# Final prompt-output stores: tiles 5 to 7 written by indexed scatter that skips the rows of the three held blocks

A Trainium2 kernel in raw Bass, reviewed for correctness before it was run.

## The reference

~~~python
import jax, jax.numpy as jnp
from jax import lax
import numpy as np
D_MODEL = 1024
BATCH = 1
SEQ = 1024
DEPTH = 1
DEC_BATCH = 8
DEC_SEQ = 1
PAST_LEN = 8192
PAGE_SIZE = 128
EPS = 1e-6
POOL_GROUPS = 4
POOL_IN = D_MODEL // 2
POOL_GC = POOL_IN // POOL_GROUPS
POOL_OUT_GC = D_MODEL // POOL_GROUPS
POOL_WINDOWS = (2, 4, 8, 16)
POOL_HIST = max(POOL_WINDOWS) - 1
RET_HEADS = 4
RET_DK = D_MODEL // 8
RET_DV = D_MODEL // RET_HEADS
RET_CHUNK = 128
ROPE_BASE = 10000.0
N_GROUPS = 4
EXPERTS_PER_GROUP = 8
N_EXPERTS = N_GROUPS * EXPERTS_PER_GROUP
TOP_K_EXPERT = 2
D_EXPERT = D_MODEL // 4
MOE_BLOCK = 128
QK_W = RET_HEADS * RET_DK
V_W = RET_HEADS * RET_DV
IN_SPLITS = (POOL_IN, POOL_IN + QK_W, POOL_IN + 2 * QK_W, POOL_IN + 2 * QK_W + V_W, POOL_IN + 2 * QK_W + V_W + D_MODEL)
IN_WIDTH = POOL_IN + 2 * QK_W + V_W + 2 * D_MODEL
kernel_name = 'hybrid_pool_retention_hmoe_step'
def rmsnorm(x, g):
    xf = x.astype(jnp.float32)
    inv = lax.rsqrt(jnp.mean(xf * xf, axis=-1, keepdims=True) + EPS)
    return (xf * inv * g.astype(jnp.float32)).astype(x.dtype)
def rotary(x, pos):
    half = x.shape[-1] // 2
    freqs = ROPE_BASE ** (-jnp.arange(half, dtype=jnp.float32) / half)
    ang = pos[:, None] * freqs[None, :]
    cos = jnp.cos(ang)[None, :, None, :]
    sin = jnp.sin(ang)[None, :, None, :]
    x1, x2 = x[..., :half], x[..., half:]
    return jnp.concatenate([x1 * cos - x2 * sin, x1 * sin + x2 * cos], axis=-1)
def pool_mixer(u, hist, hist_valid, w_pool, pool_scale):
    B, L, _ = u.shape
    full = jnp.concatenate([hist.astype(u.dtype), u], axis=1)
    valid = jnp.concatenate([hist_valid.astype(jnp.float32), jnp.ones((L,), jnp.float32)])
    cs = jnp.pad(jnp.cumsum(full.astype(jnp.float32), axis=1), ((0, 0), (1, 0), (0, 0)))
    cv = jnp.pad(jnp.cumsum(valid), (1, 0))
    hi = POOL_HIST + 1
    groups = []
    for g, w in enumerate(POOL_WINDOWS):
        sl = slice(g * POOL_GC, (g + 1) * POOL_GC)
        s = cs[:, hi:hi + L, sl] - cs[:, hi - w:hi - w + L, sl]
        n = cv[hi:hi + L] - cv[hi - w:hi - w + L]
        groups.append(s / n[None, :, None] - u[:, :, sl].astype(jnp.float32))
    pooled = jnp.stack(groups, axis=2)
    out = jnp.einsum('blgc,gcd->blgd', pooled, w_pool.astype(jnp.float32)).reshape(B, L, D_MODEL)
    out = out * pool_scale.astype(jnp.float32)
    new_hist = full[:, -POOL_HIST:]
    return out, new_hist
def retention(q, k, v, s0):
    B, L, H, _ = q.shape
    C = RET_CHUNK if L % RET_CHUNK == 0 else L
    n = L // C
    log_g = jnp.log(1.0 - jnp.exp2(-5.0 - jnp.arange(H, dtype=jnp.float32)))
    i = jnp.arange(C, dtype=jnp.float32)
    diff = i[:, None] - i[None, :]
    dmask = jnp.where(diff >= 0, jnp.exp(jnp.maximum(diff, 0.0)[None] * log_g[:, None, None]), 0.0)
    xi = jnp.exp((i[:, None] + 1.0) * log_g[None, :])
    zeta = jnp.exp((C - 1.0 - i)[:, None] * log_g[None, :])
    g_chunk = jnp.exp(C * log_g)
    def to_chunks(a):
        return jnp.moveaxis(a.reshape((B, n, C) + a.shape[2:]), 1, 0)
    def step(s, qkv):
        qc, kc, vc = qkv
        scores = jnp.einsum('bihk,bjhk->bhij', qc, kc) * dmask[None]
        o = (jnp.einsum('bhij,bjhv->bihv', scores, vc)
             + jnp.einsum('bihk,bhkv->bihv', qc, s) * xi[None, :, :, None])
        s = g_chunk[None, :, None, None] * s + jnp.einsum('bjhk,bjhv->bhkv', kc * zeta[None, :, :, None], vc)
        return s, o
    s_new, o = lax.scan(step, s0, (to_chunks(q), to_chunks(k), to_chunks(v)))
    o = jnp.moveaxis(o, 0, 1).reshape(B, L, H, v.shape[-1])
    return o, s_new
def head_group_norm(o, gain):
    B, L, H, DV = o.shape
    mu = jnp.mean(o, axis=-1, keepdims=True)
    var = jnp.mean(jnp.square(o - mu), axis=-1, keepdims=True)
    o = (o - mu) * lax.rsqrt(var + EPS)
    return o.reshape(B, L, H * DV) * gain.astype(jnp.float32)
def hier_moe(h, w_grp, w_exp, w1, w3, w2):
    T, D = h.shape
    logits_g = jnp.einsum('td,dg->tg', h, w_grp).astype(jnp.float32)
    p_grp = jax.nn.softmax(logits_g, axis=-1)
    g_idx = jnp.argmax(logits_g, axis=-1)
    p_g = jnp.take_along_axis(p_grp, g_idx[:, None], axis=1)[:, 0]
    logits_e = jnp.einsum('td,dge->tge', h, w_exp).astype(jnp.float32)
    le = jnp.take_along_axis(logits_e, g_idx[:, None, None], axis=1)[:, 0]
    top_v, top_i = lax.top_k(le, TOP_K_EXPERT)
    p_e = jax.nn.softmax(top_v, axis=-1)
    expert = g_idx[:, None] * EXPERTS_PER_GROUP + top_i
    weight = p_g[:, None] * p_e
    A = T * TOP_K_EXPERT
    a_exp = expert.reshape(A).astype(jnp.int32)
    a_w = weight.reshape(A)
    a_tok = jnp.repeat(jnp.arange(T, dtype=jnp.int32), TOP_K_EXPERT)
    order = jnp.argsort(a_exp)
    s_exp, s_tok, s_w = a_exp[order], a_tok[order], a_w[order]
    counts = jnp.bincount(a_exp, length=N_EXPERTS)
    padded = ((counts + MOE_BLOCK - 1) // MOE_BLOCK) * MOE_BLOCK
    pad_end = jnp.cumsum(padded)
    pad_start = pad_end - padded
    start = jnp.cumsum(counts) - counts
    slot = pad_start[s_exp] + (jnp.arange(A, dtype=jnp.int32) - start[s_exp])
    n_blocks = -(-A // MOE_BLOCK) + N_EXPERTS
    n_slots = n_blocks * MOE_BLOCK
    slot_tok = jnp.zeros((n_slots,), jnp.int32).at[slot].set(s_tok)
    slot_w = jnp.zeros((n_slots,), jnp.float32).at[slot].set(s_w)
    block_exp = jnp.minimum(jnp.searchsorted(pad_end, jnp.arange(n_blocks) * MOE_BLOCK, side='right'), N_EXPERTS - 1)
    def run_block(args):
        tok, w, e = args
        xb = h[tok]
        a = jax.nn.silu(xb @ w1[e]) * (xb @ w3[e])
        return ((a @ w2[e]).astype(jnp.float32) * w[:, None]).astype(h.dtype)
    out_blocks = lax.map(run_block, (slot_tok.reshape(n_blocks, MOE_BLOCK), slot_w.reshape(n_blocks, MOE_BLOCK), block_exp))
    return jax.ops.segment_sum(out_blocks.reshape(n_slots, D), slot_tok, num_segments=T)
def layer(x, pool_hist, pool_valid, ret_state, pos0, g_mix, w_in, w_pool, pool_scale, ret_gn, w_out, g_ffn, w_grp, w_exp, w1, w3, w2):
    B, L, _ = x.shape
    h = rmsnorm(x, g_mix)
    z = h @ w_in
    u, q, k, v, ga, gb = jnp.split(z, IN_SPLITS, axis=-1)
    pool_out, new_hist = pool_mixer(u, pool_hist, pool_valid, w_pool, pool_scale)
    pos = (pos0 + jnp.arange(L)).astype(jnp.float32)
    qf = rotary(q.astype(jnp.float32).reshape(B, L, RET_HEADS, RET_DK), pos)
    kf = rotary(k.astype(jnp.float32).reshape(B, L, RET_HEADS, RET_DK), pos) * (RET_DK ** -0.5)
    vf = v.astype(jnp.float32).reshape(B, L, RET_HEADS, RET_DV)
    ret, s_new = retention(qf, kf, vf, ret_state.astype(jnp.float32))
    ret_out = head_group_norm(ret, ret_gn)
    mixed = (jax.nn.sigmoid(ga.astype(jnp.float32)) * pool_out
             + jax.nn.sigmoid(gb.astype(jnp.float32)) * ret_out).astype(x.dtype)
    x = x + mixed @ w_out
    h2 = rmsnorm(x, g_ffn).reshape(B * L, D_MODEL)
    x = x + hier_moe(h2, w_grp, w_exp, w1, w3, w2).reshape(B, L, D_MODEL)
    return x, new_hist, s_new
def setup_inputs(seed: int = 0) -> dict:
    key = jax.random.key(seed)
    ks = jax.random.split(key, 18)
    def nrm(k, shape, scale):
        return jax.random.normal(k, shape, jnp.float32) * scale
    return {
        'x_prompt': nrm(ks[0], (BATCH, SEQ, D_MODEL), 1.0),
        'x_sample': nrm(ks[1], (DEC_BATCH, DEC_SEQ, D_MODEL), 1.0),
        'state_pool': nrm(ks[2], (DEPTH, DEC_BATCH, POOL_HIST, POOL_IN), 1.0),
        'state_ret': nrm(ks[3], (DEPTH, DEC_BATCH, RET_HEADS, RET_DK, RET_DV), 0.5),
        'g_mix': 1.0 + nrm(ks[4], (DEPTH, D_MODEL), 0.05),
        'w_in': nrm(ks[5], (DEPTH, D_MODEL, IN_WIDTH), D_MODEL ** -0.5),
        'w_pool': nrm(ks[6], (DEPTH, POOL_GROUPS, POOL_GC, POOL_OUT_GC), POOL_GC ** -0.5),
        'pool_scale': 1.0 + nrm(ks[7], (DEPTH, D_MODEL), 0.1),
        'ret_gn': 1.0 + nrm(ks[8], (DEPTH, D_MODEL), 0.05),
        'w_out': nrm(ks[9], (DEPTH, D_MODEL, D_MODEL), D_MODEL ** -0.5),
        'g_ffn': 1.0 + nrm(ks[10], (DEPTH, D_MODEL), 0.05),
        'w_grp': nrm(ks[11], (DEPTH, D_MODEL, N_GROUPS), D_MODEL ** -0.5),
        'w_exp': nrm(ks[12], (DEPTH, D_MODEL, N_GROUPS, EXPERTS_PER_GROUP), D_MODEL ** -0.5),
        'w1': nrm(ks[13], (DEPTH, N_EXPERTS, D_MODEL, D_EXPERT), D_MODEL ** -0.5),
        'w3': nrm(ks[14], (DEPTH, N_EXPERTS, D_MODEL, D_EXPERT), D_MODEL ** -0.5),
        'w2': nrm(ks[15], (DEPTH, N_EXPERTS, D_EXPERT, D_MODEL), D_EXPERT ** -0.5),
        'g_final': 1.0 + nrm(ks[16], (D_MODEL,), 0.05),
    }
def reference(x_prompt, x_sample, state_pool, state_ret, g_mix, w_in, w_pool, pool_scale, ret_gn, w_out, g_ffn, w_grp, w_exp, w1, w3, w2, g_final):
    bp = x_prompt.shape[0]
    yp, ys = x_prompt, x_sample
    pool_p, ret_p, pool_s, ret_s = [], [], [], []
    for l in range(DEPTH):
        params = (g_mix[l], w_in[l], w_pool[l], pool_scale[l], ret_gn[l], w_out[l], g_ffn[l], w_grp[l], w_exp[l], w1[l], w3[l], w2[l])
        yp, hp, sp = layer(yp, jnp.zeros((bp, POOL_HIST, POOL_IN), yp.dtype), jnp.zeros((POOL_HIST,), jnp.float32),
                           jnp.zeros((bp, RET_HEADS, RET_DK, RET_DV), jnp.float32), 0, *params)
        ys, hs, ss = layer(ys, state_pool[l], jnp.ones((POOL_HIST,), jnp.float32), state_ret[l], PAST_LEN, *params)
        pool_p.append(hp)
        ret_p.append(sp)
        pool_s.append(hs)
        ret_s.append(ss)
    y_prompt = rmsnorm(yp, g_final)
    y_sample = rmsnorm(ys, g_final)
    new_pool_prompt = jnp.stack(pool_p, axis=0)
    new_ret_prompt = jnp.stack(ret_p, axis=0)
    new_pool_sample = jnp.stack(pool_s, axis=0)
    new_ret_sample = jnp.stack(ret_s, axis=0)
    return (y_prompt, y_sample, new_pool_prompt, new_ret_prompt, new_pool_sample, new_ret_sample)
_drawn_inputs = setup_inputs
def setup_inputs(seed=0):
    import zlib
    import numpy as np
    out = dict(_drawn_inputs(seed))
    spreads = {}
    factors = {}
    for name, (base, spread) in spreads.items():
        noise = np.random.default_rng([zlib.crc32(name.encode()), seed]).standard_normal(out[name].shape)
        drawn = base * np.exp(spread * noise) if base else spread * noise
        out[name] = __import__('jax').numpy.asarray(drawn.astype(out[name].dtype))
    for name, factor in factors.items():
        out[name] = (out[name] * factor).astype(out[name].dtype)
    return out
~~~

## The kernel before

This version passed the check below.

Parts that the change does not touch are left out, as marked.

~~~python
from contextlib import ExitStack
import numpy as np
import concourse.bass as bass
from concourse import mybir
F32 = mybir.dt.float32
F32R = mybir.dt.float32r
BF16 = mybir.dt.bfloat16
I32 = mybir.dt.int32
U32 = mybir.dt.uint32
ALU = mybir.AluOpType
ACT = mybir.ActivationFunctionType
AX = mybir.AxisListType.X
P = 128
D = 1024
KT = D // P
SEQ, NB, NTOK = 1024, 8, 1032
NT = 9
CH = SEQ // P
TC = NTOK // 3
H = 4
DV = 256
EPS = 1e-6
HIST = 15
SPAN = HIST + SEQ + 16 * NB
LAST = NTOK - P
Q3 = 96
NE, EPG, FE = 32, 8, 256
SPILL = 16
HELD = 3
SR, SC = 8 * NB, D // 8
NBLK = NE + SPILL
SLOTS = 4
MAGIC = float(0x5F3759DF)
PAST = 8192
HCW = 2 * P + 16 + 8
HSTEP = 20
HS = 120 + HSTEP * KT
# ... lines 38 to 78 left out
IDENT, BEFORE, ONES, PLACE = 0, P, 2 * P, 3 * P
REV = 4 * P
THR = REV + 8
PAIR = THR + 8
LIVE = PAIR + 2 * NT
TILE = LIVE + 2 * NT
QMASK = TILE + 2 * NT
KMASK = QMASK + NB * 32
IOTA = KMASK + NB
MISC = IOTA + SPILL + 4
# ... lines 89 to 97 left out
class Steps:
    def __init__(self, eng, sem, carrier=None):
        self.eng, self.sem, self.carrier, self.base, self.n = eng, sem, carrier, 0, 0
    def do(self, ins):
        ins.then_inc(self.sem, 1)
        self.n += 1
        self.eng.wait_ge(self.sem, self.base + self.n)
        if self.carrier is not None:
            self.eng.sem_inc(self.carrier, 1)
# ... lines 107 to 115 left out
NEWTON = 5
# ... lines 117 to 124 left out
def step_kernel(nc, x_prompt, x_sample, state_pool, state_ret, g_mix, w_in, w_pool, pool_scale, ret_gn,
# ... lines 126 to 131 left out
    mixed_d = nc.dram_tensor("mixed_d", [NTOK, D], F32).ap()
    h2_d = nc.dram_tensor("h2_d", [NTOK, D], F32).ap()
    sum_d = nc.dram_tensor("sum_d", [NTOK, D], F32).ap()
    with ExitStack() as ctx:
        def sem(name):
            return ctx.enter_context(nc.semaphore(name))
        banks = [ctx.enter_context(nc.psum_tensor(f"bank{i}", [P, 512], F32)) for i in range(8)]
        base = -(-nc.sbuf_base // 32) * 32
        size = (nc.sbuf_top - base) // 32 * 32
        ctx.enter_context(nc.sbuf_tensor("arena", [P, size // 4], F32))
        whole = Region(nc, base, size)
        misc = whole.place("misc", [P, MISC], F32)
        small = whole.place("small", [P, 96], F32)
        bits = whole.place("bits", [P, 32], I32)
        at_hT = whole.at
        hT = [whole.place(n, [P, KT, NTOK], F32R) for n in ("hT_hi", "hT_lo")]
# ... lines 148 to 232 left out
        pair_w = rc.place("pair_w", [P, NT, 2], F32)
        idx_tok = rc.place("idx_tok", [P, NBLK], I32)
        idx_pair = rc.place("idx_pair", [P, NBLK], I32)
        spill = rc.place("spill", [P, 2 * SPILL + 1], I32)
        icol = [rc.place(f"icol{i}", [P, 1], I32) for i in range(2 * SLOTS)]
        slot_w = rc.place("slot_w", [P, NBLK], F32)
        w_split = rc.place("w_split", [P, 2 * NT, 3], F32)
        w_rest = rc.place("w_rest", [P, 2 * NT], F32)
        w_bf = nc.alloc_sbuf_tensor_at("w_bf", [P, 2 * NT], BF16, offset=rc.at)
        rc.at += -(-2 * NT * 2 // 32) * 32
        chosen = rc.place("chosen", [P, 2 * NT, NE], F32)
        pos = rc.place("pos", [P, 2 * NT], F32)
        both_b = nc.alloc_sbuf_tensor_at("both_b", [P, NT, NE], BF16, offset=rc.at)
# ... lines 246 to 264 left out
        ov_t8 = rs_.place("ov_t8", [P, 2 * NT, 8], F32)
        ov_vec = rs_.place("ov_vec", [P, 8, NBLK], F32)
        ov_hot = nc.alloc_sbuf_tensor_at("ov_hot", [P, 2 * NT, P], BF16, offset=rs_.at)
        rs_.at += 2 * NT * P * 2
        ov_planes = nc.alloc_sbuf_tensor_at("ov_planes", [P, 2 * NT, 6 * SPILL], BF16, offset=rs_.at)
        rs_.at += 2 * NT * 6 * SPILL * 2
        assert rs_.at <= rs_.end
        rr = Region(nc, at_rest, at_hT + 2 * KT * NTOK * 4 - at_rest)
        w13_hi = rr.place("w13_hi", [P, KT, 2, FE], F32R)
        w2_hi = rr.place("w2_hi", [P, 4, 512], F32R)
        rx = Region(nc, at_small, whole.end - at_small)
        xg = [(rx if i < SLOTS - 1 else ry).place(f"xg{i}", [P, D], F32) for i in range(SLOTS)]
        w2_hi_end = ry.place("w2_hi_end", [P, 4, 512], F32R)
        yb = [rx.place(f"y{i}", [P, D], F32) for i in range(2)]
        xT = [[rx.place(f"xT_{n}{i}", [P, KT, P], F32R) for n in ("hi", "lo")] for i in range(2)]
        aT = [[rx.place(f"aT_{n}{i}", [P, 2, P], F32R) for n in ("hi", "lo")] for i in range(2)]
        sig = [rx.place(f"sig{i}", [P, FE], F32) for i in range(2)]
        aa = [rx.place(f"a{i}", [P, FE], F32) for i in range(2)]
        assert rx.at <= rc.where["vec"], (rx.at, rc.where["vec"])
        w_planes = nc.alloc_sbuf_tensor_at("w_planes", [P, 2 * NT, 3, NE], BF16, offset=rx.where["y1"])
        gfin_b = rc.place("gfin_b", [P, D], F32)
        junk_f = rc.place("junk_f", [P, D], F32)
        no_row = rc.place("no_row", [P, 1], I32)
        most = rc.place("most", [P, 1], F32)
        idx_sample = rc.place("idx_sample", [P, HELD], I32)
        idx_past = rc.place("idx_past", [P, HELD], I32)
        assert rc.at <= whole.end
        fin = nc.alloc_sbuf_tensor_at("fin", [P, NT, D], F32, offset=at_W)
        assert at_W + NT * D * 4 <= rm.where["w2_1"]
        same_row = misc[0:SR, BEFORE:BEFORE + SR].rearrange("p (r i) -> p r i", i=8)
        row_of = misc[0:SR, BEFORE + SR:BEFORE + SR + NB]
        at_s = at_W + CH * D * 4
        fin_s = nc.alloc_sbuf_tensor_at("fin_s", [SR, SC], F32, offset=at_s)
        gfin_s = nc.alloc_sbuf_tensor_at("gfin_s", [SR, SC], F32, offset=at_s + 4 * SC)
        SS, MS, RS = 0, 9, 18
        TX = 36
        STAT, MEAN, VAR, GUESS, HALF, TMP, NOW, GCOL, EPSC, GFCOL = 48, 54, 55, 56, 57, 58, 60, 72, 80, 84
        LOGIT, TABLE, TOTAL = 0, 128, 320
        GROUP = 3 * P
        FIRST = [(j, tc) for tc in range(3) for j in range(3)]
        def group_cols(g):
            return slice(g * GROUP, min((g + 1) * GROUP, NTOK))
        def root_of_means(act, a, b):
            return act.activation(small[:, MS + a:MS + b], small[:, SS + a:SS + b], ACT.Sqrt,
                                  bias=small[:, EPSC:EPSC + 1])
        def turned(g, k):
            return banks[2 + (KT * g + k) % 6]
        ident = misc[:, IDENT:IDENT + P]
        HC0 = 2 * P + 16
        def head_tab(a, n):
# ... lines 315 to 320 left out
        const_in, turns_in, heads_in = sem("const_in"), sem("turns_in"), sem("head_tables_in")
        rows_in = [sem(f"rows_in{t}") for t in range(NT)]
        raw_in = [sem(f"raw_in{i}") for i in range(3)]
        misc_in = sem("misc_in")
# ... lines 325 to 339 left out
        sum_out = [sem(f"sum_out{i}") for i in range(2)]
        y_out, z_out = sem("y_out"), sem("z_out")
        mix_out = [sem(f"mixed_out{i}") for i in range(2)]
        by_pe = {n: sem(n) for n in (
# ... lines 344 to 351 left out
        by_dve = {n: sem(n) for n in (
# ... lines 353 to 355 left out
            "hot_done", "routed", "spill_known", "spill_hot", "spill_built", "up_lo", "down_lo", "xT_lo_ev", "a_done", "aT_lo_ev", "slot_w",
            "y_done", "z_done", "rows_known")}
        by_pool = {n: sem(n) for n in (
            "sgn_done", "sum_done", "icol_done",
            "parts_ready")}
        by_sp = {n: sem(n) for n in ("head_stored",)}
        S = {**by_pe, **by_act, **by_dve, **by_pool, **by_sp}
# ... lines 363 to 385 left out
        def slot_count(h, q):
            return 16 * (6 * h + q // 3 + 1 - 5 * (0 if isinstance(h, int) and h == 0 else 1))
        def first_raw(q):
            return raw[q] if q < 3 else raw_more[q - 3]
# ... lines 390 to 394 left out
        def first_tile(eng, t):
            eng.dma_start(xall[:, t, :], x_p[t * P:(t + 1) * P, :]).then_inc(rows_in[t], 16)
        FIRST_PIECES = [*range(6), *range(14, 18), *range(6, 14)]
        def first_at(q):
            return FIRST_PIECES.index(q)
        def is_first(t, n):
            return isinstance(t, int) and t < n
        def row_tile(buf, t):
            return buf[:, t, :] if isinstance(t, int) else buf[:, bass.ds(t, 1), :].rearrange("p a n -> p (a n)")
# ... lines 404 to 437 left out
        ROUND = 2 * SLOTS
        ROUNDS = (NE - 1) // ROUND
        def blocks(eng, step):
            for s in range(ROUND):
                step(s, s, 0)
            with eng.Fori(1, ROUNDS) as g:
                for s in range(ROUND):
                    step(ROUND * g + s, s, g)
            for s in range(NE - ROUND * ROUNDS):
                step(ROUND * ROUNDS + s, s, ROUNDS)
        def uses(s, g):
            return 2 * g + s // SLOTS + 1
        def expert_of(s, g):
            return 8 * (s % 4) + 2 * g + s // 4
        def sums_before(eng, s, g):
            eng.wait_ge(sum_out[s % 2], 16 * (ROUND // 2 * g + s // 2))
        MAIN_USES = [len(range(s, NE, SLOTS)) for s in range(SLOTS)]
        UPS, DOWNS = KT // 2, 2
# ... lines 456 to 458 left out
        def is_end(b):
            return isinstance(b, int) and b == NE - 1
        SUMS = [16 * len(range(i, NE - HELD, 2)) for i in range(2)]
        def high_of_down(b):
# ... lines 463 to 465 left out
        def down_piece(b, s, q):
            at = (slice(None), slice(None), slice(q * 512, (q + 1) * 512))
            return w2t[s][at], high_of_down(b)[:, 2 * q:2 * q + 2, :], w2_lo[s][at]
        def spill_count(eng):
            eng.wait_ge(S["spill_known"], after(1))
            return eng.value_load(spill[0:1, 2 * SPILL:2 * SPILL + 1], min_val=0, max_val=SPILL)
        def spilled(eng, step, build=None, end=None, many=None):
            with eng.If((spill_count(eng) if many is None else many) > 0):
                if build is not None:
                    build()
                eng.wait_ge(S["spill_built"], after(1))
                with eng.Fori(0, SPILL) as i:
                    live = eng.value_load(spill[0:1, bass.ds(i, 1)], min_val=0, max_val=1)
                    with eng.If(live > 0):
                        step(NE + i, i)
                    eng.nop()
                if end is not None:
                    end()
                eng.nop()
        SQ2, SQ3, ROOT2, ROOT3 = NT + 1, 2 * NT + 1, 5, 5 + NT
        SUMMED = tuple(("tile", t) for t in range(CH))
        ROWS_OF_BLOCK = tuple(("block", b) for b in range(NE - HELD, NE))
        ORDER = (*SUMMED, *ROWS_OF_BLOCK, ("samples", 0))
        SAMPLES = len(ORDER) - 1
        NORM_GROUPS = ((0, 3), (3, 5), (5, 8), (8, len(ORDER)))
        SSF, MSF, RSF, TXF = 0, 12, 24, 36
        GAINS = 16 * (1 + NB)
        def tile_of(n):
            kind, i = ORDER[n]
            return fin[:, i, :] if kind == "tile" else fin_s[:, :] if kind == "samples" else xg[i % SLOTS][:, :]
        def gain_of(n):
            return gfin_s[:, :] if n == SAMPLES else gfin_b[:, :]
        def rows_of(n):
            return slice(0, SR if n == SAMPLES else P)
        def norm_col(at, n):
            return small[rows_of(n), at + n:at + n + 1]
        def in_parts(rows):
            return rows.rearrange("r (i c) -> (r i) c", c=SC)
        def columns(t):
            return P if t < CH else 32
        def load_mixed(sp, t):
            s = t % 2
            if t >= 2:
                sp.wait_ge(S["ct_mm"], after(2 * (t - 1)))
            sp.wait_ge(mix_out[s], 16 * ((5 - s) * (H - 1) + 1) + 16 * (t // 2))
            if t == CH:
                sp.dma_start(mi[s][0:NB, :], mixed_d[SEQ:NTOK, :]).then_inc(mi_in[s], 16)
            else:
                sp.dma_start(mi[s][:, :], mixed_d[t * P:(t + 1) * P, :]).then_inc(mi_in[s], 16)
# ... lines 515 to 548 left out
        def stage_c_sp(sp):
# ... lines 550 to 553 left out
            def weights(b, s, g):
                if is_first(b, 2):
                    sp.wait_ge(S["wo_used"], after(b + 1))
                elif is_first(b, 3):
                    sp.wait_ge(S["w_mm"], after(NT))
                    sp.wait_ge(xg_in[0], 16)
                elif is_first(b, 4):
                    sp.wait_ge(S["h2_done"], after(NT))
                    sp.wait_ge(x2_out, 16 * (NT + 1))
                else:
                    sp.wait_ge(S["up_used"], after(KT * (b - SLOTS + 1)))
                    if not isinstance(b, int):
                        carried(sp, "sp")
                up_weights(sp, expert_of(s, g), s % SLOTS)
                if is_first(b, 1):
                    return
                if not is_first(b, SLOTS + 1):
                    sp.wait_ge(S["down_used"], after(4 * (b - SLOTS)))
                    if not isinstance(b, int):
                        carried(sp, "sp")
                down_weights(sp, expert_of((s - 1) % ROUND, g - (s == 0)), (s - 1) % SLOTS)
            sp.dma_start(gfin_b[:, :], g_final.unsqueeze(0).to_broadcast([P, D])).then_inc(gains_in, 16)
            blocks(sp, weights)
            sp.wait_ge(S["down_used"], after(4 * (NE - SLOTS)))
            down_weights(sp, expert_of((NE - 1) % ROUND, ROUNDS), (NE - 1) % SLOTS)
            def more(b, i):
                sp.wait_ge(S["down_used"], after(4 * b))
                carried(sp, "sp")
                e = sp.value_load(spill[0:1, bass.ds(i + SPILL, 1)], min_val=0, max_val=NE - 1)
                up_weights(sp, e, 0)
                down_weights(sp, e, 0)
            def tiles_landed():
                for t in range(CH):
                    sp.wait_ge(rows_in[t], 32)
            def tiles_again():
                sp.wait_ge(S["parts_ready"], after(1))
                sp.wait_ge(gains_in, GAINS)
                for t in range(CH):
                    sp.dma_start(fin[:, t, :], sum_d[t * P:(t + 1) * P, :]).then_inc(gains_in, 16)
            for i in range(2):
                sp.wait_ge(sum_out[i], SUMS[i])
            for t in range(CH):
                sp.dma_start(fin[:, t, :], sum_d[t * P:(t + 1) * P, :]).then_inc(rows_in[t], 16)
            for r in range(NB):
                sp.dma_start(gfin_s[8 * r:8 * r + 8, :], g_final.rearrange("(i c) -> i c", c=SC)).then_inc(gains_in, 16)
            spilled(sp, more, tiles_landed, tiles_again)
            sp.wait_ge(z_out, 16 * HELD)
            sp.dma_start(fin_s[:, :], in_parts(sum_d[SEQ:NTOK, :])).then_inc(rows_in[CH], 16)
            for t in range(CH):
                sp.wait_ge(S["y_done"], after(t + 1))
                sp.dma_start(y_prompt[0, t * P:(t + 1) * P, :], fin[:, t, :]).then_inc(y_out, 16)
            sp.wait_ge(y_out, 16 * CH)
            sp.wait_ge(S["y_done"], after(SAMPLES + 1))
            sp.dma_start(in_parts(y_sample.rearrange("b o d -> (b o) d")), fin_s[:, :]).then_inc(y_out, 16)
            sp.wait_ge(y_out, 16 * (CH + 1))
            sp.wait_ge(z_out, 16 * 2 * HELD)
        def turned_mixed(t, b):
            return banks[5 if t == 0 and b == 1 else b][:, :]
        def high_mixed(act, t):
            s = t % 2
            for b in range(2):
                act.wait_ge(S["ct_mm"], after(2 * t + b + 1))
                act.wait_ge(S["w_mm"], after(t - 1))
                act.activation(mT[s][0][:, 4 * b:4 * b + 4, :].rearrange("p k n -> p (k n)"), turned_mixed(t, b),
                               ACT.Copy).then_inc(S["m_hi"], 1)
        def stage_c_act(act):
            def x2_first_half(t):
                act.wait_ge(S["t2_mm"], after(2 * t + 1))
                act.wait_ge(S["l_mm"], after(t - 1))
                if t == 0:
                    act.wait_ge(S["sgn_done"], after(9 * H))
                m = columns(t)
                act.activation(h2T[t % 2][:, 0:4, 0:m], banks[6][:, 0:4 * m].rearrange("p (k n) -> p k n", k=4), ACT.Copy)\
                    .then_inc(S["h2a_ev"], 1)
            def mean(t):
                act.wait_ge(S["x2_done"], after(2 * t + 2))
                act.wait_ge(S["sq_done"], after(SQ2 + t))
                act.activation(junk_c[:, :], x2[:, t, :], ACT.Square, scale=D ** -0.5,
                               accum_out=small[:, SS + t:SS + t + 1]).then_inc(S["sq_done"], 1)
                act.wait_ge(S["sq_done"], after(SQ2 + t + 1))
# ... lines 634 to 643 left out
            def up_high(b, s, g, q):
                if q == 0:
                    act.wait_ge(w13_in[s % SLOTS], 32 * uses(s, g))
                if not is_first(b, 1):
                    act.wait_ge(S["up_used"], after(KT * (b - 1) + 2 * q + 2))
                whole_w, hi, _ = up_piece(s % SLOTS, q)
# ... lines 650 to 673 left out
            def y_out_of_psum(b, s2):
                if is_first(b, 1):
                    act.wait_ge(S["slot_w"], after(1))
                act.wait_ge(S["down_used"], after(4 * (b + 1)))
# ... lines 678 to 682 left out
            def y_stored(b, s, g):
                if not is_first(b, 2):
                    sums_before(act, s, g)
            def step_m(b, s, g):
# ... lines 687 to 697 left out
                for q in range(3, UPS):
                    up_high(b + 1, s + 1, g, q)
                if not is_first(b, 1):
                    y_stored(b - 1, s - 1, g)
                    y_out_of_psum(b - 1, (s - 1) % 2)
# ... lines 703 to 714 left out
            def held_read():
                act.wait_ge(S["z_done"], after(HELD))
                act.sem_inc(S["y_ev"], 4)
            def more(b, i):
# ... lines 719 to 733 left out
            spilled(act, more, held_read, tiles_reloaded)
            for n, (kind, i) in enumerate(ORDER):
                if kind == "tile":
                    act.wait_ge(rows_in[i], 32)
                elif kind == "block":
                    act.wait_ge(S["z_done"], after(i - (NE - HELD) + 1))
                else:
                    act.wait_ge(rows_in[CH], 48)
                act.wait_ge(S["sq_done"], after(SQ3 + n))
                act.activation(junk_f[rows_of(n), 0:tile_of(n).shape[1]], tile_of(n), ACT.Square, scale=D ** -0.5,
# ... lines 744 to 752 left out
        def three(pe, out, lhs, rhs, first, last):
            pe.matmul(out, lhs[0], rhs[0], start=first, stop=False)
            pe.matmul(out, lhs[0], rhs[1], start=False, stop=False)
            return pe.matmul(out, lhs[1], rhs[0], start=False, stop=last)
# ... lines 757 to 988 left out
        def stage_c_dve(dve, front, finish_samples, finish_samples_rest):
# ... lines 990 to 1089 left out
            for t in range(1, NT):
# ... lines 1091 to 1095 left out
                if t == 1:
                    finish_samples_rest()
                    dve.wait_ge(S["on_ready"], after(9 * H))
                    dve.wait_ge(S["sum_done"], after(9 * H))
                    dve.wait_ge(S["head_stored"], after(H))
                    dve.tensor_copy(count_b[:, :, :].rearrange("p a n -> p (a n)"), misc[:, BEFORE:BEFORE + 2 * P])
# ... lines 1102 to 1225 left out
            def whole_rows():
                for b in range(NE - HELD, NE):
                    rows = xg[b % SLOTS]
                    dve.wait_ge(xg_in[b % SLOTS], 16 * (MAIN_USES[b % SLOTS] + 1))
# ... lines 1230 to 1241 left out
            def spill_list():
# ... lines 1243 to 1246 left out
                st.do(dve.tensor_reduce(ov, ov_wide[:, :, :], AX, ALU.add))
                st.do(dve.tensor_tensor_scan(ovend, misc[:, ONES:ONES + NE], ov, 0.0, ALU.mult, ALU.add))
                st.do(dve.tensor_tensor(ovstart, ovend, ov, ALU.subtract))
                st.do(dve.tensor_tensor(ov_t8[:, :, :], along(pos[:, :], 8), thr.unsqueeze(1).to_broadcast([P, 2 * NT, 8]),
# ... lines 1251 to 1253 left out
                st.do(dve.tensor_tensor(ov_hot[:, :, :], place.unsqueeze(1).to_broadcast([P, 2 * NT, P]), along(rem, P),
                                        ALU.is_equal))
                st.do(dve.tensor_tensor(ov_tmp[:, :, :], chosen[:, :, :], ovstart.unsqueeze(1).to_broadcast([P, 2 * NT, NE]),
                                        ALU.mult))
                st.do(dve.tensor_reduce(blk, ov_tmp[:, :, :], AX, ALU.add))
# ... lines 1259 to 1262 left out
                st.do(dve.tensor_tensor(hot, iota[:, 1:SPILL + 1].unsqueeze(1).to_broadcast([P, 2 * NT, SPILL]),
                                        along(blk, SPILL), ALU.is_equal))
                st.do(dve.tensor_tensor(ov_planes[:, :, SPILL:2 * SPILL], hot, along(misc[:, PAIR:PAIR + 2 * NT], SPILL),
                                        ALU.mult))
                for i in range(3):
                    st.do(dve.tensor_tensor(ov_planes[:, :, (3 + i) * SPILL:(4 + i) * SPILL], hot,
                                            along(w_split[:, :, i], SPILL), ALU.mult))
                dve.tensor_tensor(ov_planes[:, :, 2 * SPILL:3 * SPILL], hot, along(misc[:, TILE:TILE + 2 * NT], SPILL),
                                  ALU.mult).then_inc(S["spill_hot"], 1)
                st.do(dve.tensor_tensor(ov_w[:, :, :], ovend.unsqueeze(1).to_broadcast([P, SPILL, NE]),
# ... lines 1273 to 1300 left out
            def scale_rows(n):
                dve.scalar_tensor_tensor(out=tile_of(n), in0=tile_of(n), scalar=norm_col(RSF, n), in1=gain_of(n),
                                         op0=ALU.mult, op1=ALU.mult).then_inc(S["y_done"], 1)
            dve.wait_ge(gains_in, GAINS)
            for g, (a, b) in enumerate(NORM_GROUPS):
                do(rsqrt_columns(steps, dve, *mean_root(g)))
                if a == CH:
                    dve.wait_ge(z_out, 16 * HELD)
                for n in range(a, b):
                    scale_rows(n)
        def stage_c_pool(pool):
            last_row = pool.alloc_register("last_row")
            pool.reg_mov(last_row, NTOK - 1)
            last_prompt = pool.alloc_register("last_prompt")
            pool.reg_mov(last_prompt, SEQ - 1)
            for t in range(NT):
                s = t % 2
                pool.wait_ge(S["h2_done"], after(t + 1))
                if t == 2:
                    pool.memset(no_row[:, :], 2 * NTOK).then_inc(S["icol_done"], 1)
                    pool.wait_ge(S["icol_done"], after(1))
                    carried(pool, "pool")
                    pool.indirect_dma_start(
                        out=junk_f[:, :], out_offset=None, in_=x_p,
                        in_offset=bass.IndirectOffsetOnAxis(ap=no_row[:, :], axis=0),
                        bounds_check=SEQ - 1, oob_is_err=False).then_inc(x2_out, 16)
                if t == CH:
                    pool.dma_start(h2_d[SEQ:NTOK, :], h2[s][0:NB, :]).then_inc(h2_out[s], 16)
# ... lines 1329 to 1336 left out
            def gather(b, slot, used, index):
                if not is_first(b, SLOTS):
                    pool.wait_ge(xg_in[slot], 16 * (used - 1))
                    carried(pool, "pool")
                    pool.wait_ge(S["xt2_mm"], after(2 * (b - SLOTS + 1)))
                    carried(pool, "pool")
                elif is_first(b, SLOTS) and slot == SLOTS - 1:
                    pool.wait_ge(x2_out, 16 * (NT + 1))
                if is_first(b, SLOTS):
                    index = idx_tok[:, b:b + 1]
                else:
                    pool.tensor_copy(index, idx_tok[:, bass.ds(b, 1)]).then_inc(S["icol_done"], 1)
                    pool.wait_ge(S["icol_done"], after(b - SLOTS + 2))
                    carried(pool, "pool")
                pool.indirect_dma_start(
                    out=xg[slot][:, :], out_offset=None, in_=h2_d,
                    in_offset=bass.IndirectOffsetOnAxis(ap=index, axis=0),
                    bounds_check=last_row, oob_is_err=False).then_inc(xg_in[slot], 16)
            def scatter(b, s, g, index):
                s2 = s % 2
                if is_first(b, 1):
                    pool.wait_ge(x2_out, 16 * (NT + 1))
                elif not is_first(b, 2) and g is not None:
                    sums_before(pool, s, g)
                    carried(pool, "pool")
                pool.wait_ge(S["y_ev"], after(2 * b + 2))
                carried(pool, "pool")
                if is_first(b, SLOTS):
                    index = idx_tok[:, b:b + 1]
                pool.indirect_dma_start(
                    out=sum_d, out_offset=bass.IndirectOffsetOnAxis(ap=index, axis=0),
                    in_=yb[s2][:, :], in_offset=None,
                    bounds_check=last_row, oob_is_err=False, compute_op=ALU.add).then_inc(sum_out[s2], 16)
            def step_m(b, s, g):
                gather(b, s % SLOTS, uses(s, g), icol[s][:, :])
                if not is_first(b, SLOTS):
                    scatter(b - SLOTS, s - SLOTS, g, icol[(s - SLOTS) % ROUND][:, :])
            blocks(pool, step_m)
            for b in range(NE - SLOTS, NE - HELD):
                scatter(b, b - ROUND * ROUNDS, ROUNDS, icol[b % ROUND][:, :])
            def indexed(rows):
                return bass.IndirectOffsetOnAxis(ap=rows, axis=0)
            for i in range(2):
                pool.wait_ge(sum_out[i], SUMS[i])
            for b in range(NE - HELD, NE):
                pool.wait_ge(xg_in[b % SLOTS], 16 * MAIN_USES[b % SLOTS])
                pool.wait_ge(S["xt2_mm"], after(2 * b + 2))
                pool.indirect_dma_start(out=xg[b % SLOTS][:, :], out_offset=None, in_=sum_d,
                                        in_offset=indexed(idx_tok[:, b:b + 1]),
                                        bounds_check=last_row, oob_is_err=False).then_inc(xg_in[b % SLOTS], 16)
            for t in range(CH):
                pool.wait_ge(rows_in[t], 32)
            pool.wait_ge(S["rows_known"], after(1))
            for i, b in enumerate(range(NE - HELD, NE)):
                pool.wait_ge(S["z_done"], after(i + 1))
                pool.indirect_dma_start(out=sum_d, out_offset=indexed(idx_sample[:, i:i + 1]),
                                        in_=xg[b % SLOTS][:, :], in_offset=None,
                                        bounds_check=last_row, oob_is_err=False).then_inc(z_out, 16)
            def rows_before():
                pool.wait_ge(z_out, 16 * HELD)
                for b in range(NE - HELD, NE):
                    pool.indirect_dma_start(out=sum_d, out_offset=indexed(idx_tok[:, b:b + 1]),
                                            in_=xg[b % SLOTS][:, :], in_offset=None,
                                            bounds_check=last_row, oob_is_err=False).then_inc(h2_out[0], 16)
                pool.wait_ge(h2_out[0], 16 * (5 + HELD))
            def more(b, i):
                pool.wait_ge(S["xt2_mm"], after(2 * b))
                carried(pool, "pool")
                pool.wait_ge(sum_out[0], SUMS[0] + 16 * (b - NE))
                carried(pool, "pool")
                gather(b, 0, MAIN_USES[0] + i + 1, icol[0][:, :])
                scatter(b, 0, None, icol[0][:, :])
                pool.wait_ge(sum_out[0], SUMS[0] + 16 * (b - NE + 1))
                carried(pool, "pool")
            def spill_sums():
                pool.sem_inc(S["parts_ready"], 1)
                pool.wait_ge(gains_in, GAINS + 16 * CH)
                pool.memset(idx_tok[:, NE - HELD:NE], 2 * NTOK).then_inc(S["parts_ready"], 1)
                pool.wait_ge(S["parts_ready"], after(2))
            spilled(pool, more, rows_before, spill_sums)
            pool.wait_ge(y_out, 16 * CH)
            for n, (kind, b) in enumerate(ORDER):
                if kind == "block":
                    pool.wait_ge(S["y_done"], after(n + 1))
                    pool.indirect_dma_start(out=y_prompt[0], out_offset=indexed(idx_tok[:, b:b + 1]),
                                            in_=xg[b % SLOTS][:, :], in_offset=None,
                                            bounds_check=last_prompt, oob_is_err=False).then_inc(z_out, 16)
        @block.sync
        def _(sp):
            begin(sp, by_sp)
            first_tile(sp, 0)
            first_tile(sp, 2)
            first_load(sp, 0)
            first_load(sp, 1)
            first_tile(sp, 3)
            first_load(sp, 2)
            first_load(sp, 3)
            first_tile(sp, 4)
            first_tile(sp, 5)
            first_load(sp, 4)
            first_load(sp, 5)
            first_tile(sp, 6)
            first_tile(sp, 7)
            sp.dma_start(xall[0:P - NB, CH, :], x_p[LAST:SEQ, :]).then_inc(rows_in[CH], 16)
            sp.dma_start(xall[P - NB:P, CH, :], x_s).then_inc(rows_in[CH], 16)
            sp.dma_start(cs[:, :, :], c_cs).then_inc(turns_in, 16)
            sp.dma_start(misc[:, P:MISC], c_misc[:, P:MISC]).then_inc(heads_in, 16)
            sp.wait_ge(S["xt_mm"], after(2 * KT))
            for j in (2, 0, 1):
# ... lines 1446 to 1497 left out
            def head(h, first, last):
                if first:
                    pool_loads(h, True)
                else:
                    def pieces(i):
                        for q in range(6 + 3 * i, 9 + 3 * i):
                            load_piece(sp, q, h, 18 * h + q)
                        if i == 3:
                            pool_loads(h, False)
                    tail(h - 1, pieces)
                if not last:
# ... lines 1509 to 1521 left out
                sp.dma_start(pool_s[0, :, HIST - 1:HIST, bass.ds(h * P, P)].rearrange("b a c -> (b a) c"),
                             uout[15:P:16, 1, :]).then_inc(u_out, 16)
            head(0, True, False)
            with sp.Fori(1, H - 1) as h:
                head(h, False, False)
            head(H - 1, False, True)
            tail(H - 1, lambda i: first_loads_c(sp, i))
            sp.wait_ge(fixed_out, 16)
            stage_c_sp(sp)
        def round_piece(act, q, h, n):
            if isinstance(h, int) and h == 0 and q >= 6:
                act.wait_ge(wvg_in[(q - 6) // 4], 16)
                if q == 14:
# ... lines 1535 to 1539 left out
                return
            first = isinstance(h, int) and h == 0
            if first:
                act.wait_ge(first_raw_in(q), 16)
# ... lines 1544 to 1549 left out
        def _(act):
# ... lines 1551 to 1554 left out
            def square(t):
                act.wait_ge(rows_in[t], 32 if t == CH else 16)
                act.wait_ge(S["sq_done"], after(t + 1))
                act.activation(junk_a[:, :], xall[:, t, :], ACT.Square, scale=D ** -0.5,
# ... lines 1559 to 1676 left out
        def _(pe):
# ... lines 1678 to 1759 left out
            def head(h, first):
# ... lines 1761 to 1835 left out
                def attend(c):
# ... lines 1837 to 1842 left out
                    else:
                        three(pe, banks[6][:, DV:2 * DV], [line_hi[:, at], line_lo[:, at]],
                              [wp_hi[:, :], wp_lo[:, :]], True, True)
                    pe.wait_ge(S["scm_done"], after(8 * h + c + 1 + (c == 0 and h == H - 1)))
                    pe.wait_ge(S["v_ev"], after(9 * h + c + 1))
                    values = [vb[s][:, :], v_lo[:, :]]
# ... lines 1849 to 1877 left out
            stage_c_pe(pe, lambda n: attend_samples(H - 1, n))
        def low_piece(dve, q, first=False):
            _, (hi, lo), (k, w) = piece(q, 0)
            src = first_raw(q) if first else raw[q % 3]
# ... lines 1882 to 1888 left out
        def _(dve):
# ... lines 1890 to 1949 left out
            def finish(h, c):
# ... lines 1951 to 1956 left out
                dve.wait_ge(S["sig_done"], after(9 * h + c + 1))
                dve.wait_ge(S["sum_done"], after(9 * h + c))
                bank = banks[6] if c < CH else sample_bank(h)
                o = bank[r, 0:DV]
# ... lines 1961 to 2171 left out
        def _(pool):
            pool.dma_start(misc[:, 0:P], c_misc[:, 0:P]).then_inc(const_in, 16)
            pool.dma_start(gmix[0:KT, :], g_mix[0].rearrange("(k p) -> k p", p=P)).then_inc(const_in, 16)
            begin(pool, by_pool)
            def head(h):
                pool.wait_ge(misc_in, 80 * h + 80)
                carried(pool, "pool")
                for c in range(NT + 1):
# ... lines 2180 to 2191 left out
                    if c1 >= 2:
                        pool.wait_ge(mix_out[s], 16 * ((5 - s) * h + (c1 - 2) // 2 + 1))
                        carried(pool, "pool")
                    pool.tensor_tensor(mixed[s][:, :], onorm[:, :], pgate[:, :], ALU.add).then_inc(S["sum_done"], 1)
                    pool.wait_ge(S["sum_done"], after(9 * h + c1 + 1))
                    carried(pool, "pool")
                    if c1 < CH:
# ... lines 2199 to 2208 left out
_INS = ['x_prompt', 'x_sample', 'state_pool', 'state_ret', 'g_mix', 'w_in', 'w_pool', 'pool_scale', 'ret_gn',
        'w_out', 'g_ffn', 'w_grp', 'w_exp', 'w1', 'w3', 'w2', 'g_final']
_OUTS = [(1, SEQ, D), (NB, 1, D), (1, 1, HIST, 512), (1, 1, H, P, DV), (1, NB, HIST, 512), (1, NB, H, P, DV)]
def kernel(**inputs):
# ... lines 2213 to 2222 left out
    for name, a in arrays.items():
        args.append(nc.dram_tensor(name, a.shape, _mybir.dt.from_np(a.dtype), kind="ExternalInput").ap())
    for i, shape in enumerate(_OUTS):
        args.append(nc.dram_tensor(f"out_{i}_dram", shape, _mybir.dt.float32, kind="ExternalOutput").ap())
# ... lines 2227 to 2230 left out
~~~

## The change

The last three expert blocks finish their rows in `xg` and scatter them into `y_prompt`, which used to wait until all eight plain tile stores had landed. The change stores only tiles 0 to 4 plainly and sends tiles 5 to 7 from the Pool queue as indirect scatters. Their row indices push rows owned by the held experts past the bounds check. The block scatters then wait only for the five plain stores, and tiles 5 to 7 no longer have to land before them. The indices are built on Pool during block 5 and reset to plain row numbers if blocks spill.

~~~diff
--- before.py
+++ after.py
@@ -285,8 +285,13 @@
         gfin_b = rc.place("gfin_b", [P, D], F32)
         junk_f = rc.place("junk_f", [P, D], F32)
         no_row = rc.place("no_row", [P, 1], I32)
         most = rc.place("most", [P, 1], F32)
+        held = rc.place("held", [P, 2 * NT], F32)
+        held_rows = rc.place("held_rows", [P, NT], F32)
+        row_in = rc.place("row_in", [P, 1], F32)
+        row_kept = rc.place("row_kept", [P, NT], I32)
+        row_plain = rc.place("row_plain", [P, NT], F32)
         idx_sample = rc.place("idx_sample", [P, HELD], I32)
         idx_past = rc.place("idx_past", [P, HELD], I32)
         assert rc.at <= whole.end
         fin = nc.alloc_sbuf_tensor_at("fin", [P, NT, D], F32, offset=at_W)
@@ -486,8 +491,9 @@
         SUMMED = tuple(("tile", t) for t in range(CH))
         ROWS_OF_BLOCK = tuple(("block", b) for b in range(NE - HELD, NE))
         ORDER = (*SUMMED, *ROWS_OF_BLOCK, ("samples", 0))
         SAMPLES = len(ORDER) - 1
+        PLAIN = 5
         NORM_GROUPS = ((0, 3), (3, 5), (5, 8), (8, len(ORDER)))
         SSF, MSF, RSF, TXF = 0, 12, 24, 36
         GAINS = 16 * (1 + NB)
         def tile_of(n):
@@ -598,16 +604,16 @@
                 sp.dma_start(gfin_s[8 * r:8 * r + 8, :], g_final.rearrange("(i c) -> i c", c=SC)).then_inc(gains_in, 16)
             spilled(sp, more, tiles_landed, tiles_again)
             sp.wait_ge(z_out, 16 * HELD)
             sp.dma_start(fin_s[:, :], in_parts(sum_d[SEQ:NTOK, :])).then_inc(rows_in[CH], 16)
-            for t in range(CH):
+            for t in range(PLAIN):
                 sp.wait_ge(S["y_done"], after(t + 1))
                 sp.dma_start(y_prompt[0, t * P:(t + 1) * P, :], fin[:, t, :]).then_inc(y_out, 16)
-            sp.wait_ge(y_out, 16 * CH)
+            sp.wait_ge(y_out, 16 * PLAIN)
             sp.wait_ge(S["y_done"], after(SAMPLES + 1))
             sp.dma_start(in_parts(y_sample.rearrange("b o d -> (b o) d")), fin_s[:, :]).then_inc(y_out, 16)
-            sp.wait_ge(y_out, 16 * (CH + 1))
-            sp.wait_ge(z_out, 16 * 2 * HELD)
+            sp.wait_ge(y_out, 16 * (PLAIN + 1))
+            sp.wait_ge(z_out, 16 * (2 * HELD + CH - PLAIN))
         def turned_mixed(t, b):
             return banks[5 if t == 0 and b == 1 else b][:, :]
         def high_mixed(act, t):
             s = t % 2
@@ -1366,9 +1372,25 @@
                 pool.indirect_dma_start(
                     out=sum_d, out_offset=bass.IndirectOffsetOnAxis(ap=index, axis=0),
                     in_=yb[s2][:, :], in_offset=None,
                     bounds_check=last_row, oob_is_err=False, compute_op=ALU.add).then_inc(sum_out[s2], 16)
+            kept = Steps(pool, S["sum_done"])
+            kept.base = after(9 * H)
+            def rows_kept():
+                e = [expert_of(b % ROUND, ROUNDS) for b in range(NE - HELD, NE)]
+                kept.do(pool.tensor_tensor(held[:, :], chosen[:, :, e[0]], chosen[:, :, e[1]], ALU.add))
+                for i in e[2:]:
+                    kept.do(pool.tensor_tensor(held[:, :], held[:, :], chosen[:, :, i], ALU.add))
+                kept.do(pool.tensor_scalar(row_in[:, :], misc[:, PAIR:PAIR + 1], 0.5, None, ALU.mult))
+                kept.do(pool.tensor_scalar(row_plain[:, :], misc[:, TILE:TILE + 2 * NT:2], float(P), row_in[:, 0:1],
+                                           ALU.mult, ALU.add))
+                kept.do(pool.tensor_tensor(held_rows[:, :], held[:, 0:2 * NT:2], held[:, 1:2 * NT:2], ALU.add))
+                kept.do(pool.tensor_scalar(held_rows[:, :], held_rows[:, :], 4096.0, None, ALU.mult))
+                kept.do(pool.tensor_tensor(held_rows[:, :], held_rows[:, :], row_plain[:, :], ALU.add))
+                kept.do(pool.tensor_copy(row_kept[:, :], held_rows[:, :]))
             def step_m(b, s, g):
+                if is_first(b, 6) and b == 5:
+                    rows_kept()
                 gather(b, s % SLOTS, uses(s, g), icol[s][:, :])
                 if not is_first(b, SLOTS):
                     scatter(b - SLOTS, s - SLOTS, g, icol[(s - SLOTS) % ROUND][:, :])
             blocks(pool, step_m)
@@ -1411,13 +1433,20 @@
             def spill_sums():
                 pool.sem_inc(S["parts_ready"], 1)
                 pool.wait_ge(gains_in, GAINS + 16 * CH)
                 pool.memset(idx_tok[:, NE - HELD:NE], 2 * NTOK).then_inc(S["parts_ready"], 1)
-                pool.wait_ge(S["parts_ready"], after(2))
+                pool.tensor_copy(row_kept[:, :], row_plain[:, :]).then_inc(S["parts_ready"], 1)
+                pool.wait_ge(S["parts_ready"], after(3))
             spilled(pool, more, rows_before, spill_sums)
-            pool.wait_ge(y_out, 16 * CH)
+            pool.wait_ge(rows_in[CH], 48)
             for n, (kind, b) in enumerate(ORDER):
+                if kind == "tile" and b >= PLAIN:
+                    pool.wait_ge(S["y_done"], after(n + 1))
+                    pool.indirect_dma_start(out=y_prompt[0], out_offset=indexed(row_kept[:, b:b + 1]),
+                                            in_=fin[:, b, :], in_offset=None,
+                                            bounds_check=last_prompt, oob_is_err=False).then_inc(z_out, 16)
                 if kind == "block":
+                    pool.wait_ge(y_out, 16 * PLAIN)
                     pool.wait_ge(S["y_done"], after(n + 1))
                     pool.indirect_dma_start(out=y_prompt[0], out_offset=indexed(idx_tok[:, b:b + 1]),
                                             in_=xg[b % SLOTS][:, :], in_offset=None,
                                             bounds_check=last_prompt, oob_is_err=False).then_inc(z_out, 16)
~~~

## The check

The check is the build for the chip, then a run in the instruction-level simulator with its race detector on. The run must end, and the outputs must be finite and agree with the reference within bounds. The ways it can end:

A. it passes
B. a data race: two accesses to the same memory (SBUF, PSUM or DRAM) that nothing orders, a PSUM bank conflict among them
C. a semaphore race: a wait that different increments can meet, or an increment or clear that is not ordered with a wait and can change what the wait sees
D. deadlock or hang: instructions wait on each other for ever, whether the build finds the cycle, the simulator stops, or the run times out
E. NaN or inf turns up in an output or on the way
F. wrong values: finite, but they differ from the reference by more than the check allows
G. a read of memory that was never written or still holds another tile's data, or an access out of bounds
H. the build refuses the kernel: no space, an operand or instruction that the hardware rules do not allow, or a check of the builder such as low-precision accumulation
I. the chip stops the program with an error

## The review, before the run

**DRAM rows of `y_prompt` (riskiest).** There are three writers: SP stores rows 0–639, Pool scatters tiles 5–7, and Pool scatters blocks 29–31.
- Blocks against plain tiles are ordered by `pool.wait_ge(y_out, 16 * PLAIN)`.
- Blocks against tiles 5–7 have no ordering and rely on disjoint rows. `expert_of(5..7, 3)` gives experts 15, 23 and 31, the same weights those blocks load. A row chosen by one of them gets `4096 + row`, above `last_prompt` = 1023, and is dropped. Without spill, `idx_tok` covers exactly those rows.
- Tiles 5–7 against SP's plain stores have no ordering either, but rows 640–1023 never meet rows 0–639.

A detector that charged an indirect scatter with all of `y_prompt` would object to the last pair. The old kernel already kept consecutive `sum_d` scatter-adds in flight together, and three unordered block scatters into `y_prompt`. All of those share the Pool queue, though, so the precedent is not complete. This place deserves the least trust.

**`z_out`.**
- Increments are 3 sample scatters, 3 tile scatters and 3 block scatters, so 9 × 16 = 144. SP's last wait is `16 * (2 * HELD + CH - PLAIN)` = 144.
- SP and DVE both wait for 48, meaning the first three. New increments begin only after `pool.wait_ge(rows_in[CH], 48)`. That value needs the `fin_s` load, which SP issues after its own wait for 48.
- DVE's wait at `a == CH` may now run beside later increments, but 48 can only come from the first three. The old code had the same shape: Pool waited for `y_out` 128 while SP's sample store could add more.

**`y_out`.** Five plain stores give 80 and the sample store makes 96. SP waits for 80, then `16 * (PLAIN + 1)`. Pool waits for 80. The counts agree.

**`sum_done`.** The heads leave 9·H increments. `kept.base = after(9 * H)` continues from there, all by Pool, each step waited. DVE's earlier wait for `after(9 * H)` still holds.

**`rows_kept` runs once.** Block 5 lies in the unrolled first round. `is_first(b, 6) and b == 5` is false for loop expressions and for the static tail. `e` has three entries, so there are two adds, then six more steps. Each step waits for the one before, which covers Pool-to-Pool reads across cores.

**Inputs of `rows_kept`.** `chosen` is complete before DVE can produce the `idx_tok` that gathers 0–4 already used. The visible spill code only reads it. It sits in `rc` beside `idx_tok` and `slot_w`, which must live through the blocks. The `PAIR` and `TILE` columns of `misc` are constant by then.

**Numerics.** `row_plain = TILE * 128 + PAIR / 2` needs column 0 of `PAIR` to be 2p and `TILE` to be t. It also needs `chosen` in natural expert order. The tables are not shown. `pair_w [P, NT, 2]` and the spill path, which uses an expert number directly for weights, fit this. All values are small integers, exact in F32 and after the I32 cast.

**Spill path.** `parts_ready` gets 1 + 1 + 1 and the wait is `after(3)`. `row_kept` returns to `row_plain` while the held `idx_tok` columns go out of bounds, so reloaded tiles are stored whole. SP still waits for `after(1)` only.

**`fin` reuse.** Each tile scatter waits for `y_done` at n+1. DVE scales in the order of `ORDER`, and nothing rewrites the tile.

**Deadlock.** Pool waits for SP's `fin_s` load, which needs `z_out` 48 issued earlier by Pool itself. `y_done` does not depend on the new scatters. No cycle.

**Space and operands.** The new tiles add roughly 320 bytes per partition after padding. `assert rc.at <= whole.end` decides, and the slack is not visible. The strided slices and the immediate-plus-pointer scalars are ordinary, and no PSUM is touched on Pool.

Chances: A 0.62, B 0.15, C 0.06, D 0.02, E 0.01, F 0.06, G 0.02, H 0.05, I 0.01.
Forecast: A

## The result

The version passed the check. It also gave the right result on a Trainium2 chip.

## An earlier try

An earlier version of this change failed with a semaphore race:

~~~text
SemaphoreRace: Pool (I-14365) increments semaphore 155:z_out from 48 to 64 and is not ordered after SP (I-1161)'s wait for it >= 48, which can be met by Pool (I-14257) (incremented it to 16), Pool (I-14259) (incremented it to 32), Pool (I-14261) (incremented it to 48) and also by Pool (I-14259) (incremented it to 32), Pool (I-14261) (incremented it to 48) and this update: on hardware the wait may pass after either.
~~~

From that version to this one:

~~~diff
--- before.py
+++ after.py
@@ -1431,18 +1431,19 @@
                 pool.wait_ge(sum_out[0], SUMS[0] + 16 * (b - NE + 1))
                 carried(pool, "pool")
             def spill_sums():
                 pool.sem_inc(S["parts_ready"], 1)
                 pool.wait_ge(gains_in, GAINS + 16 * CH)
                 pool.memset(idx_tok[:, NE - HELD:NE], 2 * NTOK).then_inc(S["parts_ready"], 1)
                 pool.tensor_copy(row_kept[:, :], row_plain[:, :]).then_inc(S["parts_ready"], 1)
                 pool.wait_ge(S["parts_ready"], after(3))
             spilled(pool, more, rows_before, spill_sums)
+            pool.wait_ge(rows_in[CH], 48)
             for n, (kind, b) in enumerate(ORDER):
                 if kind == "tile" and b >= PLAIN:
                     pool.wait_ge(S["y_done"], after(n + 1))
                     pool.indirect_dma_start(out=y_prompt[0], out_offset=indexed(row_kept[:, b:b + 1]),
                                             in_=fin[:, b, :], in_offset=None,
                                             bounds_check=last_prompt, oob_is_err=False).then_inc(z_out, 16)
                 if kind == "block":
                     pool.wait_ge(y_out, 16 * PLAIN)
                     pool.wait_ge(S["y_done"], after(n + 1))
~~~

## Which parts matter

Each of these was run through the same check:

- the change without its part at lines 602 to 609 (from `for t in range(CH):`) of the kernel before: failed with a data race ("RaceCondition: Single-core race (core 0) / WRITE(out_0_dram) without proper synchronization with prior op WRITE(out_0_dram) that updates y_out to 96, but this WRITE only waited on y_out >= 0. Both are SDMA packets (numbered per (queue, engine) ring, over the whole run, in the order their producers registered them): prior is packets on HWDGE queue of SP (qSPDynamicHW) engines 0,1,2,3,4,5,6,7,8,9,10,11,12,13,14,15 (#291 on engine 0); current is packet #124 on SWDGE queue 0 (qPoolDynamic) engine 0: different DMA queues, and nothing but a waited semaphore or")
- the change without its part at lines 1415 to 1420 (from `pool.wait_ge(S["parts_ready"], after(2))`) of the kernel before: deadlocked ("DeadlockException: Deadlock detected! / simulate(): machine quiescent with 5 timeline(s) still parked — deadlock: /   core 0 I-14364: parked on SemWait { wait: SyncWait { sync_type: semaphore, id: 154, ant_name: Some("y_out"), wait_mode: sem_ge_imm, wait_value: Some(128), wait_reg: None }, receive_overhead_ns: 8 }")

## Why

**Reused `z_out` count: the earlier try decides.** The first three `z_out` increments are Pool's sample scatters. SP waits for them with `sp.wait_ge(z_out, 16 * HELD)`, which is 48.

In the earlier try nothing held back a further scatter, and the tool reported that Pool "increments semaphore 155:z_out from 48 to 64 and is not ordered after SP (I-1161)'s wait for it >= 48". An increment from a new scatter could then stand in for one of the first three.

The old `pool.wait_ge(y_out, 16 * CH)` had covered this without saying so. SP issues those eight stores after its own wait for 48, so any later Pool increment of `z_out` came after that wait. The tile scatters now start before any `y_out` wait.

The repair is `pool.wait_ge(rows_in[CH], 48)`. Two loads in the opening phase give 32. The third increment is the `fin_s` load, which SP issues only after its wait for 48. DVE's wait for 48 is covered as well, because no fourth increment can exist until the first three have landed.

**Rows 640–1023 are no longer stored by SP.** SP's loop runs `for t in range(PLAIN)`. With the SP part left out, SP still stored all eight tiles, and the check failed on WRITE(out_0_dram) against a prior write "that updates y_out to 96". That is the sixth plain store, tile 5, one of the tiles Pool now scatters.

The passing version leaves SP's stores of rows 0–639 unordered with the tile scatters. The pass shows that the detector raised nothing over this; by the code the rows are disjoint.

**Held rows inside tiles 5–7.** Tile and block scatters are not ordered against each other. `row_kept` keeps them apart: a row chosen by a held expert becomes row + 4096, above `last_prompt` = 1023, and is dropped.

The held experts are `expert_of(5..7, 3)` = 15, 23 and 31, one in each of groups 1, 2 and 3. A token's two experts share a group, so it has at most one held expert. No row then has two block writers. A wrong expert number here would have let a tile scatter write a held row that its block also writes (not run).

**Blocks against tiles 0–4.** `pool.wait_ge(y_out, 16 * PLAIN)` waits for 80, which is five stores.

With the last Pool part left out, Pool stays at `pool.wait_ge(y_out, 16 * CH)`, ahead of the block scatters. SP, in its own code order, issues five plain stores and then the sample store, which is 96 in all. It then comes to its final wait on `z_out`. Pool waits for 128 that SP never produces, and by the code SP waits for scatters that Pool never issues. The tool shows the `y_out` wait for 128 parked.

**Other counts.** `z_out` ends at 3 + 3 + 3 increments, 144, and SP waits for `16 * (2 * HELD + CH - PLAIN)` = 144. `kept.base = after(9 * H)` carries on from the heads' total on `sum_done`, and every step is waited on. `parts_ready` gets three increments for `after(3)`.

**Not settled.** No run shown says that the spill path executed, so the reset of `row_kept` to `row_plain` is argued from code only. The free space left in `rc` is unseen; the build accepted it. No timing is shown.

## On a chip

The version gave the right result on a Trainium2 chip, so that run is closed. Other data and the spill branch stay open, since nothing shown says they ran on the chip. The unordered scatters rest on disjoint rows in the code, because the Trainium skill's DMA page states that nothing orders DMAs across the 16 engines.

## The review in hindsight

The forecast of A was right. The deciding step was the `z_out` paragraph: "New increments begin only after `pool.wait_ge(rows_in[CH], 48)`", followed through SP's `fin_s` load back to SP's wait for 48. That is the line whose absence failed the earlier try. The review also saw why DVE's wait is safe.

Its largest doubt, that a detector might charge an indirect scatter with all of `y_prompt`, was reasonable, because the precedents it found share one queue. The pass answers it: SP's stores and Pool's scatters to disjoint rows were accepted.

One gap is real but harmless. The review worked out experts 15, 23 and 31 but did not add that they lie in three different groups. That fact shows that no token belongs to two of the block scatters, where the review leaned on the old kernel having done the same.

## What to carry to other kernels

When a change weakens or moves a wait, list everything the old wait ordered. Here a `y_out` wait guarding data also kept later `z_out` increments behind another engine's wait on `z_out`.
When a semaphore is counted in two phases, check that the second phase's increments cannot start before the first phase's waits are certain to have been met by the first phase alone.
When work moves from one engine to another, change the stores, the waits and the counts on both sides together; the runs with one side left out ended in a data race and a deadlock.
